# Expert first-layer weights fetched as pairs of row blocks from a host-side layout, with their semaphores and the split of the up-projection loop recounted

A Trainium2 kernel in raw Bass, reviewed for correctness before it was run.

## The reference

~~~python
import jax, jax.numpy as jnp
from jax import lax
import numpy as np
D_MODEL = 1024
BATCH = 1
SEQ = 512
DEPTH = 1
CONV_CH = D_MODEL
CONV_WIDTH = 31
HEAD_DIM = 64
N_Q_HEADS = D_MODEL // HEAD_DIM
N_KV_HEADS = N_Q_HEADS // 8
GROUP = N_Q_HEADS // N_KV_HEADS
WINDOW = 128
ROT_DIM = HEAD_DIM // 4
ROPE_THETA = 500000.0
W_CONV_COLS = 2 * CONV_CH
W_Q_COLS = N_Q_HEADS * HEAD_DIM
W_KV_COLS = N_KV_HEADS * HEAD_DIM
W_GATE_COLS = 2 * D_MODEL
IN_COLS = W_CONV_COLS + W_Q_COLS + 2 * W_KV_COLS + W_GATE_COLS
N_EXPERTS = 32
TOP_K = 4
D_EXPERT = D_MODEL
SWIGLU_LIMIT = 7.0
SWIGLU_ALPHA = 1.702
EXPERT_BLOCK = 128
RMS_EPS = 1e-5
LN_EPS = 1e-5
kernel_name = "hybrid_conformer_swa_sink_moe_block"
F32 = jnp.float32
def rms_norm(x, g):
    xf = x.astype(F32)
    y = xf * lax.rsqrt(jnp.mean(xf * xf, axis=-1, keepdims=True) + RMS_EPS)
    return (y * g.astype(F32)).astype(x.dtype)
def layer_norm(x, g, b):
    xf = x.astype(F32)
    mu = jnp.mean(xf, axis=-1, keepdims=True)
    var = jnp.mean(jnp.square(xf - mu), axis=-1, keepdims=True)
    y = (xf - mu) * lax.rsqrt(var + LN_EPS)
    return (y * g.astype(F32) + b.astype(F32)).astype(x.dtype)
def partial_rotary(x, positions):
    inv_freq = ROPE_THETA ** (-jnp.arange(0, ROT_DIM, 2, dtype=F32) / ROT_DIM)
    ang = positions.astype(F32)[..., None] * inv_freq
    cos = jnp.cos(ang)[:, :, None, :]
    sin = jnp.sin(ang)[:, :, None, :]
    xr = x[..., :ROT_DIM].astype(F32)
    x1, x2 = xr[..., : ROT_DIM // 2], xr[..., ROT_DIM // 2:]
    rot = jnp.concatenate([x1 * cos - x2 * sin, x2 * cos + x1 * sin], axis=-1)
    return jnp.concatenate([rot.astype(x.dtype), x[..., ROT_DIM:]], axis=-1)
def conformer_conv_branch(a, w_dw, b_dw, g_ln, b_ln, w_proj):
    val, gate = jnp.split(a, 2, axis=-1)
    c = val * jax.nn.sigmoid(gate)
    c = lax.conv_general_dilated(
        c, w_dw[:, None, :], window_strides=(1,),
        padding=[(CONV_WIDTH - 1, 0)],
        dimension_numbers=("NWC", "WIO", "NWC"),
        feature_group_count=CONV_CH) + b_dw
    c = layer_norm(c, g_ln, b_ln)
    c = jax.nn.silu(c)
    return c @ w_proj
def sliding_window_sink_attention(q, k, v, sinks):
    B, S = q.shape[0], q.shape[1]
    nb = S // WINDOW
    qb = q.reshape(B, nb, WINDOW, N_KV_HEADS, GROUP, HEAD_DIM)
    kb = k.reshape(B, nb, WINDOW, N_KV_HEADS, HEAD_DIM)
    vb = v.reshape(B, nb, WINDOW, N_KV_HEADS, HEAD_DIM)
    pad = jnp.zeros_like(kb[:, :1])
    kk = jnp.concatenate([jnp.concatenate([pad, kb[:, :-1]], axis=1), kb], axis=2)
    vv = jnp.concatenate([jnp.concatenate([pad, vb[:, :-1]], axis=1), vb], axis=2)
    scale = HEAD_DIM ** -0.5
    s = jnp.einsum("bnqhgd,bnkhd->bnhgqk", qb, kk, preferred_element_type=F32) * scale
    q_idx = jnp.arange(WINDOW)[:, None] + WINDOW
    k_idx = jnp.arange(2 * WINDOW)[None, :]
    rel = q_idx - k_idx
    band = (rel >= 0) & (rel < WINDOW)
    first = (jnp.arange(nb)[:, None, None] > 0) | (k_idx[None] >= WINDOW)
    mask = band[None] & first
    s = jnp.where(mask[None, :, None, None], s, -jnp.inf)
    sink = jnp.broadcast_to(sinks.astype(F32).reshape(1, 1, N_KV_HEADS, GROUP, 1, 1),
                            s.shape[:-1] + (1,))
    p = jax.nn.softmax(jnp.concatenate([s, sink], axis=-1), axis=-1)[..., :-1]
    o = jnp.einsum("bnhgqk,bnkhd->bnqhgd", p.astype(vv.dtype), vv)
    return o.reshape(B, S, N_Q_HEADS * HEAD_DIM)
def moe_ffn(u, w_router, b_router, w_mlp1, b_mlp1, w_mlp2, b_mlp2):
    B, S, D = u.shape
    t = u.reshape(-1, D)
    T = t.shape[0]
    n_assign = T * TOP_K
    logits = (t @ w_router + b_router).astype(F32)
    top_val, top_idx = lax.top_k(logits, TOP_K)
    gate = jax.nn.softmax(top_val, axis=-1)
    flat_e = top_idx.reshape(-1)
    flat_tok = jnp.arange(n_assign, dtype=jnp.int32) // TOP_K
    flat_g = gate.reshape(-1)
    order = jnp.argsort(flat_e)
    se = flat_e[order]
    counts = jnp.bincount(flat_e, length=N_EXPERTS)
    padded = (counts + EXPERT_BLOCK - 1) // EXPERT_BLOCK * EXPERT_BLOCK
    starts = jnp.cumsum(counts) - counts
    pstarts = jnp.cumsum(padded) - padded
    dest = pstarts[se] + jnp.arange(n_assign) - starts[se]
    n_blk = (n_assign + EXPERT_BLOCK - 1) // EXPERT_BLOCK + N_EXPERTS
    n_rows = n_blk * EXPERT_BLOCK
    row_tok = jnp.zeros((n_rows,), jnp.int32).at[dest].set(flat_tok[order])
    row_gate = jnp.zeros((n_rows,), F32).at[dest].set(flat_g[order])
    pends = jnp.cumsum(padded)
    blk_start = jnp.arange(n_blk) * EXPERT_BLOCK
    blk_e = jnp.minimum(jnp.sum(blk_start[:, None] >= pends[None, :], axis=1), N_EXPERTS - 1)
    xs = t[row_tok].reshape(n_blk, EXPERT_BLOCK, D)
    def expert_block(args):
        xb, e = args
        h = xb @ w_mlp1[e] + b_mlp1[e]
        glu, lin = jnp.split(h, 2, axis=-1)
        glu = jnp.minimum(glu, SWIGLU_LIMIT)
        lin = jnp.clip(lin, -SWIGLU_LIMIT, SWIGLU_LIMIT)
        a = glu * jax.nn.sigmoid(SWIGLU_ALPHA * glu) * (lin + 1)
        return a @ w_mlp2[e] + b_mlp2[e]
    ys = lax.map(expert_block, (xs, blk_e)).reshape(n_rows, D)
    out = jnp.zeros((T, D), u.dtype).at[row_tok].add(ys * row_gate[:, None].astype(ys.dtype))
    return out.reshape(B, S, D)
def setup_inputs(seed: int = 0) -> dict:
    key = jax.random.key(seed)
    ks = jax.random.split(key, 20)
    L, D, C, E, F = DEPTH, D_MODEL, CONV_CH, N_EXPERTS, D_EXPERT
    nrm = lambda k, shape, fan: jax.random.normal(k, shape, F32) * (fan ** -0.5)
    x = jax.random.normal(ks[0], (BATCH, SEQ, D), F32)
    positions = jnp.broadcast_to(jnp.arange(SEQ, dtype=jnp.int32), (BATCH, SEQ))
    return {
        "x": x,
        "positions": positions,
        "g_mix_norm": 1.0 + 0.02 * jax.random.normal(ks[1], (L, D), F32),
        "w_in": nrm(ks[2], (L, D, IN_COLS), D),
        "w_dw": nrm(ks[3], (L, CONV_WIDTH, C), CONV_WIDTH),
        "b_dw": 0.01 * jax.random.normal(ks[4], (L, C), F32),
        "g_conv_ln": 1.0 + 0.02 * jax.random.normal(ks[5], (L, C), F32),
        "b_conv_ln": 0.01 * jax.random.normal(ks[6], (L, C), F32),
        "w_conv_out": nrm(ks[7], (L, C, D), C),
        "attn_sinks": 0.5 * jax.random.normal(ks[8], (L, N_Q_HEADS), F32),
        "w_attn_out": nrm(ks[9], (L, N_Q_HEADS * HEAD_DIM, D), N_Q_HEADS * HEAD_DIM),
        "w_out": nrm(ks[10], (L, D, D), D),
        "g_ffn_norm": 1.0 + 0.02 * jax.random.normal(ks[11], (L, D), F32),
        "w_router": nrm(ks[12], (L, D, E), D),
        "b_router": 0.01 * jax.random.normal(ks[13], (L, E), F32),
        "w_mlp1": nrm(ks[14], (L, E, D, 2 * F), D),
        "b_mlp1": 0.01 * jax.random.normal(ks[15], (L, E, 2 * F), F32),
        "w_mlp2": nrm(ks[16], (L, E, F, D), F),
        "b_mlp2": 0.01 * jax.random.normal(ks[17], (L, E, D), F32),
        "g_final": 1.0 + 0.02 * jax.random.normal(ks[18], (D,), F32),
    }
def reference(x, positions, g_mix_norm, w_in, w_dw, b_dw, g_conv_ln, b_conv_ln, w_conv_out,
              attn_sinks, w_attn_out, w_out, g_ffn_norm, w_router, b_router,
              w_mlp1, b_mlp1, w_mlp2, b_mlp2, g_final):
    B, S, D = x.shape
    h = x
    split_at = np.cumsum([W_CONV_COLS, W_Q_COLS, W_KV_COLS, W_KV_COLS]).tolist()
    for l in range(DEPTH):
        u = rms_norm(h, g_mix_norm[l])
        proj = u @ w_in[l]
        a_conv, q, k, v, gates = jnp.split(proj, split_at, axis=-1)
        y_conv = conformer_conv_branch(a_conv, w_dw[l], b_dw[l], g_conv_ln[l],
                                       b_conv_ln[l], w_conv_out[l])
        q = partial_rotary(q.reshape(B, S, N_Q_HEADS, HEAD_DIM), positions)
        k = partial_rotary(k.reshape(B, S, N_KV_HEADS, HEAD_DIM), positions)
        v = v.reshape(B, S, N_KV_HEADS, HEAD_DIM)
        y_attn = sliding_window_sink_attention(q, k, v, attn_sinks[l]) @ w_attn_out[l]
        g_conv, g_attn = jnp.split(jax.nn.sigmoid(gates), 2, axis=-1)
        h = h + (g_conv * y_conv + g_attn * y_attn) @ w_out[l]
        u2 = rms_norm(h, g_ffn_norm[l])
        h = h + moe_ffn(u2, w_router[l], b_router[l], w_mlp1[l], b_mlp1[l],
                        w_mlp2[l], b_mlp2[l])
    return rms_norm(h, g_final)
_drawn_inputs = setup_inputs
def setup_inputs(seed=0):
    import zlib
    import numpy as np
    out = dict(_drawn_inputs(seed))
    spreads = {}
    factors = {'b_conv_ln': 2.803, 'attn_sinks': 5.901, 'b_mlp1': 8.0, 'b_mlp2': 8.0, 'g_final': 2.906}
    for name, (base, spread) in spreads.items():
        noise = np.random.default_rng([zlib.crc32(name.encode()), seed]).standard_normal(out[name].shape)
        drawn = base * np.exp(spread * noise) if base else spread * noise
        out[name] = __import__('jax').numpy.asarray(drawn.astype(out[name].dtype))
    for name, factor in factors.items():
        out[name] = (out[name] * factor).astype(out[name].dtype)
    return out
~~~

## The kernel before

This version passed the check below.

Parts that the change does not touch are left out, as marked.

~~~python
from contextlib import ExitStack
import numpy as np
import concourse.bass as bass
from concourse import mybir
F32 = mybir.dt.float32
F32R = mybir.dt.float32r
BF16 = mybir.dt.bfloat16
I32 = mybir.dt.int32
ALU = mybir.AluOpType
ACT = mybir.ActivationFunctionType
AX = mybir.AxisListType
P = 128
D = 1024
SEQ = 512
TT = SEQ // P
KB = D // P
TAPS = 31
HALO = TAPS - 1
CW = SEQ + HALO
HEADS = 16
KV = 2
HD = 64
WIN = 128
SCALE = HD ** -0.5
EPS = 1e-5
E = 32
TOPK = 4
CAP = 96
G = 32
NG = CAP // G
K_EACH = 5
FC = 256
LIMIT = 7.0
ALPHA = 1.702
MORE = (SEQ * TOPK) // CAP
NSLOT = 4
LIST = 3
I_MEAN, I_VAR = 10, 13
NU = 16
C_CONV, C_Q, C_KV, C_GATE, C_COUT, C_AOUT, C_WOUT, N_CHUNK = 0, 16, 24, 28, 44, 52, 60, 68
SKIP = 27
def used(n):
    return n + 1 if isinstance(n, int) and n < SKIP else n
def loads(n):
    return n // NSLOT + 1 - (n > SKIP and n % NSLOT == SKIP % NSLOT)
def upper(t, n):
    return (t.hi_early if n < C_COUT else t.hi_late)[(used(n) - 1) % 2]
K_ID, K_MEAN, K_ONE, K_ROT, K_MASK = 0, 128, 256, 384, 512
K_FREQ = K_MASK + 512
K_HALFPI = K_FREQ + 1
K_PAD = K_HALFPI + 1
K_ROW = K_PAD + NG
K_P = K_ROW + NG
K_E = K_P + 1
K_TILE = K_E + E
K_W = K_TILE + TT
B_TRI, B_ONE, B_SLOT = 0, 128, 256
HOT = NG * P + CAP
B_TOK = B_SLOT + HOT
B_W = B_TOK + TT * 3
V_DW, V_BDW, V_GLN, V_BLN, V_GMIX, V_BR = 0, 248, 256, 264, 272, 280
V_W = 281
TWO_PI = 2.0 * np.pi
PI_A = 6.28125
PI_B = float(np.floor((TWO_PI - PI_A) * 2**20) / 2**20)
PI_C = float(TWO_PI - PI_A - PI_B)
ROUND = 1.5 * 2.0**23
MASKED = -1e30
CONV_SUM = (C_KV, C_KV + 1, C_KV + 2, C_GATE + 2, C_GATE + 5, C_GATE + 9, C_GATE + I_MEAN + 1)
UNROUTED = 4096.0
NOWHERE = 1024.0
class Tensors:
# ... lines 73 to 84 left out
def at(ap3, i):
    return ap3[:, bass.ds(i, 1), :].rearrange("p a n -> p (a n)")
def halves(ap, n):
    return ap.rearrange("p (a n) -> p a n", n=n)
def rotated(t, j):
    return t.kT[:, j, WIN:] if j < KV else t.qT[:, j - KV, :]
def bias_part(x):
    return x % TT, x // TT, (0, 1, 2, 3, 6, 7, 0, 1)[x]
def gated_bias(pe, t, x):
    j, c, b = bias_part(x)
    pe.matmul(t.bank[b][:, :], t.gT[:, j, :], t.b2[:, c * SEQ:(c + 1) * SEQ], start=True, stop=True).then_inc(t.s_bias, 1)
def heads_of(ap, u):
    hp, blk = (u // 8) * 4 + (u % 2) * 2, (u // 2) % 4
    return ap[:, hp:hp + 2, blk * WIN:(blk + 1) * WIN]
def dense_half(nc, t):
    bank = t.bank
    ident = t.kf[:, K_ID:K_ID + P]
    eps = t.eps[:, 0:1]
    with nc.Block() as block:
        @block.sync
        def _(sp):
            for q in range(4):
                sp.dma_start(t.xT[:, 2 * q:2 * q + 2, :], t.d_xT[:, 2 * q:2 * q + 2, :]).then_inc(t.s_xT[q], 16)
                if q == 0:
                    sp.dma_start(t.kf[:, :], t.d_kf).then_inc(t.s_kf, 16)
            for s in range(NSLOT):
                sp.dma_start(t.wring[:, s, :], t.d_dense[s]).then_inc(t.s_w[s], 16)
            with sp.Fori(1, C_KV // NSLOT) as r:
                for s in range(NSLOT):
                    sp.wait_ge(t.s_prod, (r - 1) * NSLOT + s + 1)
                    sp.dma_start(t.wring[:, s, :], t.d_dense[bass.ds(r * NSLOT + s, 1)].rearrange("a p n -> (a p) n")).then_inc(t.s_w[s], 16)
            for n in range(C_KV, C_GATE + NSLOT):
                if n != SKIP:
                    if n - NSLOT != SKIP:
                        sp.wait_ge(t.s_prod, used(n - NSLOT))
                    sp.dma_start(t.wring[:, n % NSLOT, :], t.d_dense[n]).then_inc(t.s_w[n % NSLOT], 16)
            with sp.Fori(C_GATE // NSLOT + 1, N_CHUNK // NSLOT) as r:
                for s in range(NSLOT):
                    sp.wait_ge(t.s_prod, (r - 1) * NSLOT + s)
                    sp.dma_start(t.wring[:, s, :], t.d_dense[bass.ds(r * NSLOT + s, 1)].rearrange("a p n -> (a p) n")).then_inc(t.s_w[s], 16)
            sp.wait_ge(t.s_prod, used(C_WOUT - 1))
            sp.dma_start(t.h[:, :, :], t.d_x.rearrange("(a p) d -> p a d", p=P)).then_inc(t.s_x, 16)
            sp.wait_ge(t.s_merge, 2 * KB)
            for k in range(KB - 2):
                sp.dma_start(t.w1[:, k, :], t.d_w1[0, k * P:(k + 1) * P, :]).then_inc(t.s_w1[k], 16)
            for j in range(4):
                sp.dma_start(t.w2[:, j, :, :], t.d_w2[0, j * FC:(j + 1) * FC, :].rearrange("(a p) n -> p a n", p=P)).then_inc(t.s_w2[j], 16)
            sp.wait_ge(t.s_prod, used(N_CHUNK - 1))
            for k in range(KB - 2, KB):
                sp.dma_start(t.w1[:, k, :], t.d_w1[0, k * P:(k + 1) * P, :]).then_inc(t.s_w1[k], 16)
            for j in range(TT):
                sp.wait_ge(t.s_u2, j + 1)
                sp.dma_start(t.d_u2[j * P:(j + 1) * P, :], t.u2[:, j, :]).then_inc(t.s_u2out, 16)
            sp.wait_ge(t.s_u2out, 16 * TT)
        @block.gpsimd
        def _(pool):
            pool.memset(t.cT[:, :, 0:HALO], 0.0).then_inc(t.s_zero, 1)
            pool.memset(t.kT[:, :, 0:WIN], 0.0).then_inc(t.s_zero, 1)
            pool.memset(t.v[:, 0, :], 0.0).then_inc(t.s_zero, 1)
            def zero_rows():
                pool.wait_ge(t.s_rope, 2)
                pool.memset(t.zrow[:, :], 0.0).then_inc(t.s_zero, 1)
                pool.wait_ge(t.s_zero, 4)
                pool.dma_start(t.d_acc[SEQ:SEQ + P, :], t.zrow[:, :]).then_inc(t.s_scat, 48)
            def weight_rest(slot, hi, count):
                pool.wait_ge(t.s_whi, count)
                pool.tensor_tensor(t.wlo[:, slot, :], t.wring[:, slot, :], hi.bitcast(F32), ALU.subtract).then_inc(t.s_wlo, 1)
            def rest(x, hi, lo, k, count):
                pool.wait_ge(t.s_hi, count)
                pool.tensor_tensor(lo[:, k, :], x[:, k, :], hi[:, k, :].bitcast(F32), ALU.subtract).then_inc(t.s_lo, 1)
            def add_rows(which, rows, k):
                if k > 1:
                    pool.wait_ge(t.s_csum, which * (KB - 1) + k - 1)
                total = t.csum[:, which, :]
                pool.tensor_tensor(total, rows[:, 0, :] if k == 1 else total, rows[:, k, :], ALU.add).then_inc(t.s_csum, 1)
            def add_conv(k):
                pool.wait_ge(t.s_conv, k + 1)
                add_rows(0, t.cv, k)
            for n in range(2):
                weight_rest(n, upper(t, n), n + 1)
            for k in range(KB):
                rest(t.uT, t.u_hi, t.u_lo, k, k + 1)
            zero_rows()
            for n in range(2, NSLOT):
                weight_rest(n, upper(t, n), n + 1)
            with pool.Fori(1, C_KV // NSLOT) as r:
                for s in range(NSLOT):
                    weight_rest(s, upper(t, s), r * NSLOT + s + 1)
            for n in range(C_KV, C_COUT):
                if n != SKIP:
                    weight_rest(n % NSLOT, upper(t, n), used(n))
# ... lines 176 to 200 left out
        def _(act):
# ... lines 202 to 224 left out
            with act.Fori(0, C_Q // NSLOT) as r:
                for s in range(NSLOT):
                    act.wait_ge(t.s_prod, r * 4 + s + 1)
                    if s % 2 == 0:
                        act.activation(t.cT[:, bass.ds(r * 2 + s // 2, 1), HALO:CW].rearrange("p a n -> p (a n)"), bank[s][:, :], ACT.Copy).then_inc(t.s_evac, 1)
                    else:
                        act.activation(at(t.gates, r * 2 + s // 2 + KB), bank[s][:, :], ACT.Sigmoid).then_inc(t.s_evac, 1)
# ... lines 232 to 280 left out
            for u in range(NU):
# ... lines 282 to 289 left out
                if u == 0:
                    weight_upper((C_COUT + 1) % NSLOT, upper(t, C_COUT + 1), 16 * loads(C_COUT + 1))
                elif u % 2 and u > 1:
                    n = C_COUT + (u + 1) // 2
                    act.wait_ge(t.s_prod, used(n - 2))
# ... lines 295 to 324 left out
        def _(pe):
            def parts(out, lhs_hi, lhs_lo, rhs_hi, rhs_lo, start, stop):
                for i, (a, b) in enumerate(((lhs_hi, rhs_hi), (lhs_lo, rhs_hi), (lhs_hi, rhs_lo))):
                    mm = pe.matmul(out, a, b, start=start and i == 0, stop=stop and i == 2)
                return mm
            def product(out, s, hi, count, rhs_hi, rhs_lo, ks=range(KB), ready=False):
# ... lines 331 to 431 left out
            for k in range(KB):
# ... lines 433 to 435 left out
                for j in range(TT):
                    for c in range(2):
                        tok, col = slice(j * P, (j + 1) * P), slice(c * SEQ, (c + 1) * SEQ)
                        mm = parts(bank[2 * j + c][:, :], t.mix_hi[:, k, tok], t.mix_lo[:, k, tok], upper(t, n)[:, col], t.wlo[:, n % NSLOT, col],
                                   k == 0, k == KB - 1)
                    if k == KB - 1 and j < TT - 1:
                        mm.then_inc(t.s_rows, 1)
                mm.then_inc(t.s_prod, 1)
# ... lines 444 to 487 left out
        def _(dve):
# ... lines 489 to 512 left out
            with dve.Fori(0, KB) as i:
# ... lines 514 to 516 left out
                def tap(k):
                    return t.cT[:, bass.ds(i, 1), k:k + SEQ].rearrange("p a n -> p (a n)")
                def weight(k):
                    return t.chan[:, bass.ds(i * TAPS + V_DW + k, 1)]
                dve.wait_ge(t.s_evac, i * 2 + 2)
                conv.link(dve.tensor_tensor(tap(HALO), tap(HALO), at(t.gates, i + KB), ALU.mult), base)
                conv.add(dve.tensor_scalar(even, tap(0), weight(0), t.chan[:, bass.ds(i + V_BDW, 1)], ALU.mult, ALU.add))
                conv.add(dve.tensor_scalar(odd, tap(1), weight(1), None, ALU.mult))
                for k in range(2, TAPS):
# ... lines 526 to 592 left out
            for u in range(NU):
# ... lines 594 to 601 left out
                output_rest(u)
                if u % 2 == 0 and u:
                    gate_conv(u // 2 - 1)
            gate_conv(KB - 1)
# ... lines 606 to 685 left out
            step.link(dve.scalar_tensor_tensor(extra, isx, NOWHERE, extra, ALU.mult, ALU.add))
            step.add(dve.tensor_scalar(t.listcol[:, 1:2], t.run[:, E - 1:E], float(E), None, ALU.add))
            step.link(dve.tensor_scalar(own, own, pnum, None, ALU.add))
            step.link(dve.tensor_scalar(t.below[:, :], t.kf[:, K_E:K_E + E], own, None, ALU.is_equal))
            step.link(dve.tensor_tensor(t.below[:, :], t.below[:, :], t.cnt[:, :], ALU.mult))
            step.link(dve.tensor_reduce(own, t.below[:, :], AX.X, ALU.add))
            step.link(dve.tensor_tensor(own, own, extra, ALU.subtract))
            step.link(dve.tensor_scalar(t.listcol[:, 2:3], own, 0.0, None, ALU.max))
            dve.sem_inc(t.s_list, 1)
            dve.tensor_scalar(t.diag[:, :], ident, extra, None, ALU.mult).then_inc(t.s_diag, 1)
            dve.wait_ge(t.s_listrow, 1)
            step.link(dve.tensor_copy(t.lists[:, :], bank[7][0:1, 0:LIST * P]))
            for j in range(TT):
                step.add(dve.tensor_copy(t.bring[:, j, :, 0:3], t.kb[:, B_TOK + 3 * j:B_TOK + 3 * j + 3].unsqueeze(1).to_broadcast([P, E, 3])))
            dve.wait_ge(t.s_gate, 1)
            dve.wait_ge(t.s_gT, TT)
            step.link(dve.tensor_copy(t.bring[:, :, :, 3], t.gate[:, :, :]))
            step.link(dve.tensor_tensor(t.gate[:, :, :], t.gate[:, :, :], t.bring[:, :, :, 3], ALU.subtract))
            step.link(dve.tensor_copy(t.bring[:, :, :, 4], t.gate[:, :, :]))
            step.link(dve.tensor_tensor(t.gate[:, :, :], t.gate[:, :, :], t.bring[:, :, :, 4], ALU.subtract))
            step.link(dve.tensor_copy(t.bring[:, :, :, 5], t.gate[:, :, :]))
            dve.wait_ge(t.s_first, 1)
            dve.tensor_copy(t.first[:, :], bank[4][:, 0:P]).then_inc(t.s_efirst, 1)
def mixture(nc, t):
    bank = t.bank
    ident = t.kf[:, K_ID:K_ID + P]
    PT, PX, PY = (5, 0, 1), (3, 4), (6, 7)
    with nc.Block() as block:
        def expert_of(eng, i):
            return eng.value_load(t.lists[0:1, bass.ds(i, 1)], min_val=0, max_val=E - 1)
        def piece_count(eng):
            return eng.value_load(t.lists[0:1, P:P + 1], min_val=E, max_val=E + MORE)
        @block.sync
        def _(sp):
            n = piece_count(sp)
            sp.dma_start(t.gfin[:, :], t.d_gfin.partition_broadcast(P)).then_inc(t.s_fin, 16)
            for j in range(TT):
                sp.wait_ge(t.s_acc, TT + j + 1)
                sp.dma_start(t.d_acc[j * P:(j + 1) * P, :], t.h[:, j, :]).then_inc(t.s_accout, 16)
            with sp.Fori(1, n) as i:
                e = expert_of(sp, i)
                for k in range(KB):
                    sp.wait_ge(t.s_w1used, i * KB + (k + 1 - KB))
                    sp.dma_start(t.w1[:, k, :], t.d_w1[bass.ds(e, 1), k * P:(k + 1) * P, :].rearrange("a p n -> (a p) n")).then_inc(t.s_w1[k], 16)
                for j in range(4):
                    sp.wait_ge(t.s_w2used, i * 4 + (j - 3))
                    sp.dma_start(t.w2[:, j, :, :],
                                 t.d_w2[bass.ds(e, 1), j * FC:(j + 1) * FC, :].rearrange("e (a p) n -> p (e a) n", p=P)).then_inc(t.s_w2[j], 16)
        @block.gpsimd
        def _(pool):
            n = piece_count(pool)
            def gather():
                pool.indirect_dma_start(out=t.xg[:, :], out_offset=None, in_=t.d_u2, in_offset=bass.IndirectOffsetOnAxis(ap=t.gidx[:, 0:1], axis=0)).then_inc(t.s_gather, 16)
            pool.wait_ge(t.s_gidx, 1)
            gather()
            pool.wait_ge(t.s_accout, 16 * TT)
            with pool.Fori(0, n) as i:
                pool.wait_ge(t.s_gidx, i + 2)
                pool.wait_ge(t.s_xt, i * 2 + 2)
                pool.sem_inc(t.s_go, 1)
                gather()
                for g in range(NG):
                    pool.wait_ge(t.s_ysb, i * NG + g + 2)
                    pool.wait_ge(t.s_sidx, i + 1)
                    pool.sem_inc(t.s_go, 1)
                    pool.indirect_dma_start(out=t.d_acc4, out_offset=bass.IndirectOffsetOnAxis(ap=t.sidx[:, g:g + 1], axis=0), in_=t.ysb[:, g, :],
                                            in_offset=None, compute_op=ALU.add).then_inc(t.s_scat, 16)
            pool.wait_ge(t.s_gather, n * 16 + 16)
            pool.wait_ge(t.s_scat, n * 48 + 48)
        @block.scalar
        def _(act):
            n = piece_count(act)
            def turn(i):
                act.wait_ge(t.s_xt, i * 2 + 1)
                act.activation(t.xe[:, 0:4, :], halves(bank[PX[0]][:, 0:4 * CAP], CAP), ACT.Copy).then_inc(t.s_xe, 1)
            turn(0)
            with act.Fori(0, n) as i:
                act.wait_ge(t.s_spread, i + 1)
                act.wait_ge(t.s_hfree, i * NG + NG)
                for half in range(2):
                    act.activation(t.b1[:, half * FC:(half + 1) * FC], bank[PY[half]][:, FC:], ACT.Copy).then_inc(t.s_b1, 1)
                for g in range(NG):
                    act.wait_ge(t.s_glu, i * NG + g + 1)
                    act.activation(t.sig[:, g, :], t.hb[:, g, 0:FC], ACT.Sigmoid, scale=ALPHA).then_inc(t.s_sig, 1)
                turn(i + 1)
                act.wait_ge(t.s_scat, i * 48 + 48)
                for g in range(NG):
                    if g < NG - 1:
                        act.wait_ge(t.s_y, i * (NG - 1) + g + 1)
                    else:
                        act.wait_ge(t.s_w2used, i * 4 + 4)
                    act.activation(t.ysb[:, g, :], bank[PY[g % 2]][:, 0:FC], ACT.Copy, scale=t.sgate[:, bass.ds(i * NG + g, 1)]).then_inc(t.s_ysb, 1)
        @block.tensor
        def _(pe):
            n = piece_count(pe)
            def dispatch(i):
                e = expert_of(pe, i)
                pe.wait_ge(t.s_hot, i + 1)
                for g in range(NG):
                    for j in range(TT):
                        pe.matmul(bank[5][:, 8 * g:8 * g + 6], t.hot[:, j, g * P:(g + 1) * P], t.bring[:, j, bass.ds(e, 1), :].rearrange("p a n -> p (a n)"),
                                  start=(j == 0), stop=(j == TT - 1))
                for j in range(TT):
                    mm = pe.matmul(bank[5][0:CAP, 32:35], t.hot[:, j, NG * P:], t.bring[:, j, bass.ds(e, 1), 0:3].rearrange("p a n -> p (a n)"),
                                   start=(j == 0), stop=(j == TT - 1), tile_position=(0, 0))
                mm.then_inc(t.s_disp, 1)
            def spread_bias(i):
                pe.wait_ge(t.s_pick, i + 1)
                for half in range(2):
                    mm = pe.matmul(bank[PY[half]][:, FC:], t.pick[:, :], t.b1all[:, half * FC:(half + 1) * FC], start=True, stop=True)
                mm.then_inc(t.s_spread, 1)
            def turn(i):
                pe.wait_ge(t.s_gather, i * 16 + 16)
                for c in range(2):
                    for x in range(4):
                        k = 4 * c + x
                        mm = pe.transpose(bank[PX[c]][:, x * CAP:(x + 1) * CAP], t.xg[:, k * P:(k + 1) * P], ident[0:CAP, 0:CAP])
                    mm.then_inc(t.s_xt, 1)
            def up(k, g):
                for c in range(4):
                    cols = t.w1[:, k, :].rearrange("p (a n) -> p a n", a=2)[:, :, c * FC:(c + 1) * FC]
                    mm = pe.matmul(halves(bank[g][c * G:(c + 1) * G, :], FC), t.xe[:, k, g * G:(g + 1) * G], cols,
                                   start=(k == 0), stop=(k == KB - 1), tile_position=(0, c * G))
                return mm
            def turn_act(i, g):
                pe.wait_ge(t.s_a, i * NG + g + 1)
                for x in range(2):
                    mm = pe.transpose(bank[PT[g]][:, x * P:(x + 1) * P], t.a[:, g, x * P:(x + 1) * P], ident)
                mm.then_inc(t.s_at, 1)
            def down(i, g, last):
                pe.wait_ge(t.s_ae, i * NG + g + 2)
                pe.wait_ge(t.s_ysb, i * NG + (2 if g == 2 else 1))
                if g == 0:
                    pe.wait_ge(t.s_b1, i * 2 + 2)
                for b in range(4):
                    if g == 0:
                        pe.wait_ge(t.s_w2[b], i * 16 + 16)
                    for x in range(2):
                        for c in range(4):
                            mm = pe.matmul(bank[PY[g % 2]][c * G:(c + 1) * G, 0:FC], t.aT[:, g, x, b * G:(b + 1) * G], t.w2[:, b, x, c * FC:(c + 1) * FC],
                                           start=(b == 0 and x == 0), stop=(b == 3 and x == 1), tile_position=(0, c * G))
                    if g == last:
                        mm.then_inc(t.s_w2used, 1)
                if g < last:
                    mm.then_inc(t.s_y, 1)
            def work(i, groups):
                last = groups - 1
                for k in range(K_EACH):
                    pe.wait_ge(t.s_w1[k], i * 16 + 16)
                    for g in range(groups):
                        mm = up(k, g)
                    mm.then_inc(t.s_w1used, 1)
                    if k == 0:
                        pe.wait_ge(t.s_slots, i + 1)
                        pe.wait_ge(t.s_ysb, i * NG + 1)
                        dispatch(i + 1)
                        spread_bias(i)
                for g in range(groups):
                    for k in range(K_EACH, KB):
                        if g == 0:
                            pe.wait_ge(t.s_w1[k], i * 16 + 16)
                        mm = up(k, g)
                        if g == last:
                            mm.then_inc(t.s_w1used, 1)
                    if g < last:
                        mm.then_inc(t.s_up, 1)
                if groups < NG:
                    pe.wait_ge(t.s_w1used, i * KB + KB)
                    pe.sem_inc(t.s_up, 1)
                pe.wait_ge(t.s_slots, i + 2)
                turn_act(i, 0)
                turn(i + 1)
                turn_act(i, 1)
                down(i, 0, last)
                if groups == NG:
                    turn_act(i, 2)
                else:
                    pe.wait_ge(t.s_ae, i * NG + 3)
                    pe.sem_inc(t.s_at, 1)
                down(i, 1, last)
                if groups == NG:
                    down(i, 2, last)
                else:
                    pe.wait_ge(t.s_w2used, i * 4 + 4)
                    pe.sem_inc(t.s_y, 1)
            dispatch(0)
            for x in range(TT, 2 * TT):
                if x >= TT + 2:
                    pe.wait_ge(t.s_acc, x - TT - 1)
                gated_bias(pe, t, x)
            pe.wait_ge(t.s_acc, TT)
            turn(0)
            pe.wait_ge(t.s_acc, 2 * TT)
            with pe.Fori(0, n) as i:
                pe.wait_ge(t.s_xe, i * 2 + 2)
                pe.wait_ge(t.s_hfree, i * NG + NG)
                pe.wait_ge(t.s_ae, i * NG + 1)
                tokens = pe.value_load(t.lists[0:1, bass.ds(i + 2 * P, 1)], min_val=0, max_val=SEQ)
                with pe.If(tokens > (NG - 1) * G):
                    work(i, NG)
                with pe.Else():
                    work(i, NG - 1)
        @block.vector
        def _(dve):
            n = piece_count(dve)
            dve.sem_inc(t.s_hfree, NG)
            dve.sem_inc(t.s_ysb, 1)
            dve.sem_inc(t.s_ae, 1)
            def find(i, chain, base):
                e = expert_of(dve, i)
                for j in range(TT):
                    ins = dve.tensor_scalar(t.hot[:, j, :], t.kb[:, B_SLOT:B_SLOT + HOT], t.first[:, bass.ds(i, 1)],
                                            t.place[:, j, bass.ds(e, 1)], ALU.add, ALU.is_equal)
                    if j < TT - 1:
                        chain.add(ins)
                chain.sync(0, base)
                ins.then_inc(t.s_hot, 1)
            def slots(i, chain, base):
                dve.wait_ge(t.s_disp, i + 1)
                chain.add(dve.tensor_copy(t.slot[:, :, :], bank[5][:, 0:24].rearrange("p (a n) -> p a n", n=8)[:, :, 0:6]))
                dve.tensor_copy(t.rowf[:, 0:2], bank[5][0:CAP, 32:34]).then_inc(t.s_slots, 1)
                chain.sync(0, base)
                dve.wait_ge(t.s_slots, i + 2)
                q, r, one = (t.slot[:, :, c] for c in range(3))
                chain.add(dve.tensor_tensor(t.rowf[:, 2:3], t.rowf[:, 0:1], t.rowf[:, 1:2], ALU.add))
                chain.add(dve.tensor_tensor(q, q, r, ALU.add))
                chain.link(dve.tensor_tensor(one, one, t.kf[:, K_PAD:K_PAD + NG], ALU.mult), base)
                dve.tensor_scalar(t.gidx[:, :], t.rowf[:, 2:3], 0.25, None, ALU.mult).then_inc(t.s_gidx, 1)
                chain.add(dve.tensor_tensor(q, q, t.kf[:, K_ROW:K_ROW + NG], ALU.add))
                chain.link(dve.tensor_tensor(t.slot[:, :, 3], t.slot[:, :, 3], t.slot[:, :, 4], ALU.add), base)
                chain.link(dve.tensor_tensor(t.srow[:, bass.ds(i * NG, NG)], q, one, ALU.add), base)
                chain.link(dve.tensor_tensor(t.sgate[:, bass.ds(i * NG, NG)], t.slot[:, :, 3], t.slot[:, :, 5], ALU.add), base)
            def pick(i):
                e = expert_of(dve, i)
                dve.tensor_copy(halves(t.pick[:, :], G), t.kf[:, bass.ds(e * 4 + K_ID, 4)].unsqueeze(2).to_broadcast([P, 4, G])).then_inc(t.s_pick, 1)
            def turn(i):
                dve.wait_ge(t.s_xt, i * 2 + 2)
                dve.tensor_copy(t.xe[:, 4:8, :], halves(bank[PX[1]][:, 0:4 * CAP], CAP)).then_inc(t.s_xe, 1)
            def gated(i, g, chain, base):
                if g < NG - 1:
                    dve.wait_ge(t.s_up, i * (NG - 1) + g + 1)
                else:
                    dve.wait_ge(t.s_w1used, i * KB + KB)
                if g == 0:
                    dve.wait_ge(t.s_b1, i * 2 + 2)
                dve.tensor_tensor(t.hb[:, g, :], bank[g][:, :], t.b1[:, :], ALU.add).then_inc(t.s_hfree, 1)
                dve.wait_ge(t.s_hfree, i * NG + g + 1 + NG)
                dve.tensor_scalar(t.hb[:, g, 0:FC], t.hb[:, g, 0:FC], LIMIT, None, ALU.min).then_inc(t.s_glu, 1)
                chain.link(dve.tensor_scalar(t.hb[:, g, FC:], t.hb[:, g, FC:], LIMIT, -LIMIT, ALU.min, ALU.max), base)
                dve.wait_ge(t.s_glu, i * NG + g + 1)
                chain.link(dve.scalar_tensor_tensor(t.a[:, g, :], t.hb[:, g, FC:], 1.0, t.hb[:, g, 0:FC], ALU.add, ALU.mult), base)
            def swiglu(i, g):
                dve.wait_ge(t.s_sig, i * NG + g + 1)
                dve.tensor_tensor(t.a[:, g, :], t.a[:, g, :], t.sig[:, g, :], ALU.mult).then_inc(t.s_a, 1)
            def turned(i, g):
                dve.wait_ge(t.s_at, i * NG + g + 1)
                dve.tensor_copy(t.aT[:, g, :, :], halves(bank[PT[g]][:, 0:2 * P], P)).then_inc(t.s_ae, 1)
            pre = Chain(dve, t.s_pre)
            pick(0)
            dve.sem_inc(t.s_slots, 1)
            find(0, pre, 0)
            slots(0, pre, 0)
            for x in range(2 * TT):
                j, c, b = bias_part(x)
                half = t.h[:, j, c * SEQ:(c + 1) * SEQ]
                dve.wait_ge(t.s_bias, x + 1)
                dve.tensor_tensor(half, half, bank[b][:, :], ALU.add).then_inc(t.s_acc, 1)
            turn(0)
            STEPS = 3 + 8 + 2 * NG
            with dve.Fori(0, n) as i:
                step, base = Chain(dve, t.s_step), i * STEPS
                find(i + 1, step, base)
                slots(i + 1, step, base)
                dve.wait_ge(t.s_spread, i + 1)
                dve.sem_inc(t.s_passed, 1)
                pick(i + 1)
                dve.wait_ge(t.s_scat, i * 48 + 48)
                dve.tensor_copy(t.sidx[:, :], t.srow[:, bass.ds(i * NG, NG)]).then_inc(t.s_sidx, 1)
                for g in range(2):
                    gated(i, g, step, base)
                    swiglu(i, g)
                turned(i, 0)
                gated(i, 2, step, base)
                turn(i + 1)
# ... lines 970 to 999 left out
def build(nc, io):
    with ExitStack() as ctx:
# ... lines 1002 to 1014 left out
        t.d_b1 = io["d_b1"]
        t.d_w1 = io["d_w1"]
        t.d_w2 = io["d_w2"]
        t.out = io["out"]
        def sb(name, shape, dt=F32):
            return ctx.enter_context(nc.sbuf_tensor(name, shape, dt))
# ... lines 1021 to 1024 left out
        def sem(name):
            return ctx.enter_context(nc.semaphore(name))
        def sems(name, n):
            return [sem(f"{name}_{i}") for i in range(n)]
        t.d_acc = nc.dram_tensor("acc", (SEQ + P, D), F32, kind="Internal").ap()
        t.d_acc4 = t.d_acc.rearrange("r (c n) -> (r c) n", n=FC)
        t.d_u2 = nc.dram_tensor("u2_rows", (SEQ, D), F32, kind="Internal").ap()
        big, big_r = rounded("big", [P, 24576])
        t.w1 = big[:, 0:16384].rearrange("p (k n) -> p k n", k=KB)
        t.w2 = big[:, 16384:24576].rearrange("p (j a n) -> p j a n", j=4, a=2)
        t.qT = halves(big[:, 0:4096], SEQ)
# ... lines 1036 to 1094 left out
        t.bank = [ctx.enter_context(nc.psum_tensor(f"bank{i}", [P, 512], F32)) for i in range(8)]
# ... lines 1096 to 1159 left out
        t.s_u2out = sem("s_u2out")
        t.s_list = sem("s_list")
        t.s_listrow = sem("s_listrow")
        t.s_rows = sem("s_rows")
        t.s_xcos = sem("s_xcos")
        t.s_lna = sem("s_lna")
        t.s_accout = sem("s_accout")
        t.s_w1used = sem("s_w1used")
        t.s_w2used = sem("s_w2used")
        t.s_gather = sem("s_gather")
        t.s_gidx = sem("s_gidx")
        t.s_xt = sem("s_xt")
        t.s_ysb = sem("s_ysb")
        t.s_sidx = sem("s_sidx")
        t.s_xe = sem("s_xe")
        t.s_pick = sem("s_pick")
        t.s_b1 = sem("s_b1")
        t.s_spread = sem("s_spread")
        t.s_passed = sem("s_passed")
        t.s_glu = sem("s_glu")
        t.s_sig = sem("s_sig")
        t.s_y = sem("s_y")
        t.s_hot = sem("s_hot")
        t.s_disp = sem("s_disp")
        t.s_a = sem("s_a")
        t.s_at = sem("s_at")
        t.s_ae = sem("s_ae")
        t.s_hfree = sem("s_hfree")
        t.s_up = sem("s_up")
        t.s_slots = sem("s_slots")
        t.s_pre = sem("s_pre")
        t.s_step = sem("s_step")
        t.s_go = sem("s_go")
        t.s_fin = sem("s_fin")
        t.s_res = sem("s_res")
        t.s_out = sem("s_out")
        t.s_fss = sem("s_fss")
        t.s_froot = sem("s_froot")
        t.s_frec = sem("s_frec")
        t.s_xT = sems("s_xT", 4)
        t.s_w = sems("s_w", NSLOT)
        t.s_w1 = sems("s_w1", KB)
        t.s_w2 = sems("s_w2", 4)
        t.s_hin = sems("s_hin", TT)
        dense_half(nc, t)
        mixture(nc, t)
        finish(nc, t)
def constants():
    p = np.arange(P)
    kf = np.zeros((P, K_W), np.float32)
    kf[:, K_ID:K_ID + P] = np.eye(P)
    kf[:, K_MEAN:K_MEAN + P] = 1.0 / D
    kf[:, K_ONE:K_ONE + P] = 1.0
    rot = HD // 8
    for head in range(2):
        for d in range(rot):
            kf[head * HD + d + rot, K_ROT + head * HD + d] = -1.0
            kf[head * HD + d, K_ROT + head * HD + d + rot] = 1.0
            freq = np.float32(500000.0) ** np.float32(-2.0 * d / (2 * rot))
            kf[head * HD + d, K_FREQ] = kf[head * HD + d + rot, K_FREQ] = freq
    q, k = np.arange(WIN)[:, None] + WIN, np.arange(2 * WIN)[None, :]
    band = (q - k >= 0) & (q - k < WIN)
    kf[:, K_MASK:K_MASK + 256] = np.where(band, 0.0, MASKED)
    kf[:, K_MASK + 256:K_MASK + 512] = np.where(band & (k >= WIN), 0.0, MASKED)
    kf[:, K_HALFPI] = np.pi / 2
    tile, token = p // G, p % G
    kf[:, K_TILE:K_TILE + TT] = p[:, None] // E == np.arange(TT)
    for g in range(NG):
        pad = 4 * (SEQ + g * G + token)
        kf[:, K_PAD + g] = -pad
        kf[:, K_ROW + g] = pad + tile
    kf[:, K_P] = p
    kf[:, K_E:K_E + E] = np.arange(E)
    kb = np.zeros((P, B_W), np.float32)
    kb[:, B_TRI:B_TRI + P] = p[:, None] < p[None, :]
    kb[:, B_ONE:B_ONE + P] = 1.0
    for g in range(NG):
        kb[:, B_SLOT + g * P:B_SLOT + (g + 1) * P] = g * G + token[None, :]
    kb[:, B_SLOT + NG * P:B_SLOT + HOT] = np.arange(CAP)
    for j in range(TT):
        kb[:, B_TOK + 3 * j:B_TOK + 3 * j + 3] = np.stack([np.full(P, 4 * P * j), 4 * p, np.ones(P)], 1)
    return kf, kb
def lay_out(a):
    def blocks(w):
        n = w.shape[1] // P
        return w.reshape(KB, P, n, P).transpose(2, 1, 0, 3).reshape(n, P, KB * P)
    def by_channel(v):
        return v.reshape(KB, P).T
    w_in = a["w_in"][0]
    conv_value, conv_gate, wq, wk, wv, gates = np.split(w_in, np.cumsum([D, D, D, KV * HD, KV * HD]), axis=1)
    pairs = np.stack([blocks(conv_value), blocks(conv_gate)], 1).reshape(16, P, D)
    twice = np.concatenate([wk[:, 0:HD], wk[:, 0:HD], wk[:, HD:], wk[:, HD:]], 1)
    dense = np.concatenate([
        pairs, blocks(wq), blocks(twice), blocks(wv), np.zeros((1, P, D), np.float32), blocks(gates),
        blocks(a["w_conv_out"][0]), blocks(a["w_attn_out"][0]), a["w_out"][0].reshape(KB, P, D)])
    kf, kb = constants()
    w_dw = a["w_dw"][0].reshape(TAPS, KB, P).transpose(2, 1, 0).reshape(P, KB * TAPS)
    router_bias = np.tile(a["b_router"][0], TT).reshape(P, 1)
    chan = np.concatenate([w_dw] + [by_channel(a[x][0]) for x in ("b_dw", "g_conv_ln", "b_conv_ln", "g_mix_norm")] + [router_bias], 1)
    sinks = a["attn_sinks"][0].reshape(4, 2, 2).transpose(0, 2, 1).reshape(HEADS)
    b1 = a["b_mlp1"][0].reshape(E, 2, 4, FC).transpose(0, 2, 1, 3).reshape(4 * E, 2 * FC)
    return {
        "d_kf": kf, "d_kb": kb, "d_dense": dense, "d_chan": chan,
        "d_x": a["x"][0], "d_xT": a["x"][0].T.reshape(KB, P, SEQ).transpose(1, 0, 2),
        "d_pos": a["positions"].astype(np.int32).reshape(SEQ), "d_sinks": sinks,
        "d_wr": a["w_router"][0].reshape(KB, P, E).transpose(1, 0, 2).reshape(P, KB * E),
        "d_gffn": a["g_ffn_norm"][0], "d_gfin": a["g_final"],
        "d_b2": np.tile(a["b_mlp2"][0], (TT, 1)), "d_b1": b1,
        "d_w1": a["w_mlp1"][0], "d_w2": a["w_mlp2"][0],
    }
def kernel(**inputs):
    import concourse.bacc as bacc
    from concourse.bass_utils import run_bass_kernel_spmd as run
    arrays = {k: np.ascontiguousarray(v) for k, v in lay_out({k: np.asarray(v) for k, v in inputs.items()}).items()}
    nc = bacc.Bacc("TRN2", target_bir_lowering=False, num_devices=1)
    io = {name: nc.dram_tensor(f"in_{name}", x.shape, mybir.dt.from_np(x.dtype), kind="ExternalInput").ap() for name, x in arrays.items()}
    io["out"] = nc.dram_tensor("out_rows", (SEQ, D), F32, kind="ExternalOutput").ap()
    build(nc, io)
    r = run(nc, [{f"in_{k}": v for k, v in arrays.items()}], core_ids=[0])
    return r.results[0]["out_rows"].reshape(1, SEQ, D)
~~~

## The change

The first expert matrix is now fetched in four transfers of two 128-row blocks each, instead of eight transfers of one block. The host lays `w_mlp1` out as `(E, PAIRS, P, 2, 2*D)`, so each partition's share of a transfer is one contiguous 16 KiB run. The ready semaphores `s_w1` and the release counter `s_w1used` count pairs. `K_EACH` drops from 5 to 4 so that the boundary between the two halves of the up-projection falls between pairs.

~~~diff
--- before.py
+++ after.py
@@ -27,9 +27,10 @@
 TOPK = 4
 CAP = 96
 G = 32
 NG = CAP // G
-K_EACH = 5
+K_EACH = 4
+PAIRS = KB // 2
 FC = 256
 LIMIT = 7.0
 ALPHA = 1.702
 MORE = (SEQ * TOPK) // CAP
@@ -124,15 +125,14 @@
                     sp.dma_start(t.wring[:, s, :], t.d_dense[bass.ds(r * NSLOT + s, 1)].rearrange("a p n -> (a p) n")).then_inc(t.s_w[s], 16)
             sp.wait_ge(t.s_prod, used(C_WOUT - 1))
             sp.dma_start(t.h[:, :, :], t.d_x.rearrange("(a p) d -> p a d", p=P)).then_inc(t.s_x, 16)
             sp.wait_ge(t.s_merge, 2 * KB)
-            for k in range(KB - 2):
-                sp.dma_start(t.w1[:, k, :], t.d_w1[0, k * P:(k + 1) * P, :]).then_inc(t.s_w1[k], 16)
+            for q in range(PAIRS - 1):
+                sp.dma_start(t.w1[:, 2 * q:2 * q + 2, :], t.d_w1[0, q]).then_inc(t.s_w1[q], 16)
             for j in range(4):
                 sp.dma_start(t.w2[:, j, :, :], t.d_w2[0, j * FC:(j + 1) * FC, :].rearrange("(a p) n -> p a n", p=P)).then_inc(t.s_w2[j], 16)
             sp.wait_ge(t.s_prod, used(N_CHUNK - 1))
-            for k in range(KB - 2, KB):
-                sp.dma_start(t.w1[:, k, :], t.d_w1[0, k * P:(k + 1) * P, :]).then_inc(t.s_w1[k], 16)
+            sp.dma_start(t.w1[:, KB - 2:KB, :], t.d_w1[0, PAIRS - 1]).then_inc(t.s_w1[PAIRS - 1], 16)
             for j in range(TT):
                 sp.wait_ge(t.s_u2, j + 1)
                 sp.dma_start(t.d_u2[j * P:(j + 1) * P, :], t.u2[:, j, :]).then_inc(t.s_u2out, 16)
             sp.wait_ge(t.s_u2out, 16 * TT)
@@ -723,11 +723,11 @@
                 sp.wait_ge(t.s_acc, TT + j + 1)
                 sp.dma_start(t.d_acc[j * P:(j + 1) * P, :], t.h[:, j, :]).then_inc(t.s_accout, 16)
             with sp.Fori(1, n) as i:
                 e = expert_of(sp, i)
-                for k in range(KB):
-                    sp.wait_ge(t.s_w1used, i * KB + (k + 1 - KB))
-                    sp.dma_start(t.w1[:, k, :], t.d_w1[bass.ds(e, 1), k * P:(k + 1) * P, :].rearrange("a p n -> (a p) n")).then_inc(t.s_w1[k], 16)
+                for q in range(PAIRS):
+                    sp.wait_ge(t.s_w1used, i * PAIRS + (q + 1 - PAIRS))
+                    sp.dma_start(t.w1[:, 2 * q:2 * q + 2, :], t.d_w1[bass.ds(e, 1), q].rearrange("e p a n -> (e p) a n")).then_inc(t.s_w1[q], 16)
                 for j in range(4):
                     sp.wait_ge(t.s_w2used, i * 4 + (j - 3))
                     sp.dma_start(t.w2[:, j, :, :],
                                  t.d_w2[bass.ds(e, 1), j * FC:(j + 1) * FC, :].rearrange("e (a p) n -> p (e a) n", p=P)).then_inc(t.s_w2[j], 16)
@@ -830,28 +830,30 @@
                     mm.then_inc(t.s_y, 1)
             def work(i, groups):
                 last = groups - 1
                 for k in range(K_EACH):
-                    pe.wait_ge(t.s_w1[k], i * 16 + 16)
+                    if k % 2 == 0:
+                        pe.wait_ge(t.s_w1[k // 2], i * 16 + 16)
                     for g in range(groups):
                         mm = up(k, g)
-                    mm.then_inc(t.s_w1used, 1)
+                    if k % 2:
+                        mm.then_inc(t.s_w1used, 1)
                     if k == 0:
                         pe.wait_ge(t.s_slots, i + 1)
                         pe.wait_ge(t.s_ysb, i * NG + 1)
                         dispatch(i + 1)
                         spread_bias(i)
                 for g in range(groups):
                     for k in range(K_EACH, KB):
-                        if g == 0:
-                            pe.wait_ge(t.s_w1[k], i * 16 + 16)
+                        if g == 0 and k % 2 == 0:
+                            pe.wait_ge(t.s_w1[k // 2], i * 16 + 16)
                         mm = up(k, g)
-                        if g == last:
+                        if g == last and k % 2:
                             mm.then_inc(t.s_w1used, 1)
                     if g < last:
                         mm.then_inc(t.s_up, 1)
                 if groups < NG:
-                    pe.wait_ge(t.s_w1used, i * KB + KB)
+                    pe.wait_ge(t.s_w1used, i * PAIRS + PAIRS)
                     pe.sem_inc(t.s_up, 1)
                 pe.wait_ge(t.s_slots, i + 2)
                 turn_act(i, 0)
                 turn(i + 1)
@@ -924,9 +926,9 @@
             def gated(i, g, chain, base):
                 if g < NG - 1:
                     dve.wait_ge(t.s_up, i * (NG - 1) + g + 1)
                 else:
-                    dve.wait_ge(t.s_w1used, i * KB + KB)
+                    dve.wait_ge(t.s_w1used, i * PAIRS + PAIRS)
                 if g == 0:
                     dve.wait_ge(t.s_b1, i * 2 + 2)
                 dve.tensor_tensor(t.hb[:, g, :], bank[g][:, :], t.b1[:, :], ALU.add).then_inc(t.s_hfree, 1)
                 dve.wait_ge(t.s_hfree, i * NG + g + 1 + NG)
@@ -1197,9 +1199,9 @@
         t.s_froot = sem("s_froot")
         t.s_frec = sem("s_frec")
         t.s_xT = sems("s_xT", 4)
         t.s_w = sems("s_w", NSLOT)
-        t.s_w1 = sems("s_w1", KB)
+        t.s_w1 = sems("s_w1", PAIRS)
         t.s_w2 = sems("s_w2", 4)
         t.s_hin = sems("s_hin", TT)
         dense_half(nc, t)
         mixture(nc, t)
@@ -1264,9 +1266,9 @@
         "d_pos": a["positions"].astype(np.int32).reshape(SEQ), "d_sinks": sinks,
         "d_wr": a["w_router"][0].reshape(KB, P, E).transpose(1, 0, 2).reshape(P, KB * E),
         "d_gffn": a["g_ffn_norm"][0], "d_gfin": a["g_final"],
         "d_b2": np.tile(a["b_mlp2"][0], (TT, 1)), "d_b1": b1,
-        "d_w1": a["w_mlp1"][0], "d_w2": a["w_mlp2"][0],
+        "d_w1": a["w_mlp1"][0].reshape(E, PAIRS, 2, P, 2 * D).transpose(0, 1, 3, 2, 4), "d_w2": a["w_mlp2"][0],
     }
 def kernel(**inputs):
     import concourse.bacc as bacc
     from concourse.bass_utils import run_bass_kernel_spmd as run
~~~

## The check

The check is the build for the chip, then a run in the instruction-level simulator with its race detector on. The run must end, and the outputs must be finite and agree with the reference within bounds. The ways it can end:

A. it passes
B. a data race: two accesses to the same memory (SBUF, PSUM or DRAM) that nothing orders, a PSUM bank conflict among them
C. a semaphore race: a wait that different increments can meet, or an increment or clear that is not ordered with a wait and can change what the wait sees
D. deadlock or hang: instructions wait on each other for ever, whether the build finds the cycle, the simulator stops, or the run times out
E. NaN or inf turns up in an output or on the way
F. wrong values: finite, but they differ from the reference by more than the check allows
G. a read of memory that was never written or still holds another tile's data, or an access out of bounds
H. the build refuses the kernel: no space, an operand or instruction that the hardware rules do not allow, or a check of the builder such as low-precision accumulation
I. the chip stops the program with an error

## The review, before the run

The risk lies in three places: the recounted `s_w1used`, the coarser release of `t.w1`, and the new five-dimensional source.

**Layout.** `reshape(E, PAIRS, 2, P, 2 * D).transpose(0, 1, 3, 2, 4)` gives element `[e,q,p,a,n] = w[e, (2q+a)*128+p, n]`. The destination `t.w1[:, 2*q:2*q+2, :]` puts it at block `k = 2q+a`, partition `p`. `up(k, g)` reads `t.w1[:, k, :]`, so it sees the same numbers as before. `np.ascontiguousarray` in `kernel` makes the transposed view dense before its shape is declared.

**Access patterns.** `t.d_w1[0, q]` is `[128, 2, 2048]`, equal to the destination. `t.d_w1[bass.ds(e, 1), q]` is `[1, 128, 2, 2048]`, and `"e p a n -> (e p) a n"` folds a size-one dimension. The old `"a p n -> (a p) n"` on a row slice folded a size-one dimension with the same kind of stride mismatch, and it passed. An integer index beside a dynamic slice already occurs in `t.place[:, j, bass.ds(e, 1)]`. The dtype pair is unchanged. A 16 KiB row over 128 partitions is far below the 65,535-descriptor limit in the Trainium skill's page "DMA: Bandwidth & Descriptors".

**`s_w1[q]`.** The dense phase adds 16 to each of the four: `q` 0 to 2 in the loop, then `PAIRS - 1` alone. SP trips 1 to n-1 add 16 each. PE waits for `i * 16 + 16` at k = 0, 2, 4, 6, on indices 0, 1, 2, 3. Odd k is covered by the even k before it. No wait on a single-block index is left in the code shown. The next load into a pair starts only after that pair's release, so two loads never count on one semaphore at once.

**`s_w1used`.** The first loop increments at k = 1 and 3. The second increments at k = 5 and 7 when `g == last`. That is four per trip, in pair order, for `groups` 3 and 2 alike. SP waits for `i * PAIRS + (q + 1 - PAIRS)`: trip 1 asks for 1, 2, 3, 4, and trip 2 asks for 5 to 8. `gated(i, 2)` and the two-group branch both wait for `i * PAIRS + PAIRS`, which is the k = 7 increment of trip i.

**Overwriting `t.w1`.** Pair 0 is released by the last matmul at k = 1. All k = 0 matmuls precede it on PE, with `dispatch` and `spread_bias` in between. The Trainium skill's page "TensorE: Matmul & The Clock Gate" says matmuls start and end in program order. The old code relied on the same order across groups and column tiles. Pair 2 is released at k = 5 of the last group, after every group has used blocks 4 and 5.

**Overlay in `big`.** Pairs 0 to 2 fill columns 0 to 12287 after `s_merge`. Pair 3 fills 12288 to 16383 after `s_prod`. These are the same regions behind the same waits as the old `range(KB - 2)` and `range(KB - 2, KB)`.

**PSUM.** Groups keep banks 0, 1, 2 with `start=(k == 0)` and `stop=(k == KB - 1)`. Moving k = 4 into the second loop keeps each bank's accumulation order, so rounding is unchanged. `s_up` still gets two increments per trip. No matmul carries both `s_up` and `s_w1used`, since one needs `g < last` and the other `g == last`. The guards on reusing banks 0, 1 and 5 (`s_a`) and 6 and 7 (`s_ysb`, `s_b1`) are untouched.

**Deadlock.** Trip i of SP needs only releases from trip i-1. Inside `work`, PE releases pair 0 after waiting for pair 0's load, `s_slots`, `s_ysb`, `s_hot` and `s_pick`, and these are met by work already under way. The SP order of w1 then w2 is kept. The larger first transfer only delays the start.

**Least trusted.** The dynamic slice on a five-dimensional DRAM tensor followed by an integer index is the only form that is new to the builder. The nearest uses in this kernel make a refusal unlikely.

Chances: A 93%, B 1.5%, C 1%, D 1%, E 0.3%, F 1%, G 0.5%, H 1.5%, I 0.2%.

Forecast: A.

## The result

The version passed the check. It also gave the right result on a Trainium2 chip.

## Which parts matter

Each of these was run through the same check:

- the change without its part at lines 128 to 134 (from `for k in range(KB - 2):`) of the kernel before: was refused by the build ("IndexError: slice (Some(0), Some(128), None) for dimension 1 is out of range [0, 4] for [32, 4, 128, 2, 2048] /   line 1280, in kernel: build(nc, io) /   line 1207, in build: dense_half(nc, t)")
- the change without its part at lines 727 to 837 (from `for k in range(KB):`) of the kernel before: was refused by the build ("IndexError: slice (Some(0), Some(128), None) for dimension 1 is out of range [0, 4] for [32, 4, 128, 2, 2048] /   line 1277, in kernel: build(nc, io) /   line 1205, in build: mixture(nc, t)")
- the change without its part at lines 853 to 928 (from `pe.wait_ge(t.s_w1used, i * KB + KB)`) of the kernel before: deadlocked ("DeadlockException: Deadlock detected! / simulate(): machine quiescent with 11 timeline(s) still parked — deadlock: /   core 0 I-4473: parked on SemWait { wait: SyncWait { sync_type: semaphore, id: 176, ant_name: Some("s_ysb"), wait_mode: sem_ge_reg, wait_value: None, wait_reg: Some("Pool_tmp_4469") }, receive_overhead_ns: 8 }")

## Why

The shape of `d_w1`, the number of transfers per trip, the count in `s_w1used` and `K_EACH` changed together. Of the three runs with a part left out, two failed on the shape and one on the count; none isolates the number of transfers.

**Shape.** The host now gives `[32, 4, 128, 2, 2048]`. Leaving the old slices in the dense half or in `mixture` was refused with "slice (Some(0), Some(128), None) for dimension 1 is out of range [0, 4]". These old slices were caught at build because rows 0 to 128 do not fit the new dimension 1, which has size 4. The order inside the layout is a different matter: a plain `reshape(E, PAIRS, P, 2, 2 * D)` without the transpose has the same shape, so the new slices would be in range, but it puts row `256*q + 2*p + a` at `[e, q, p, a]` and the numbers would be wrong (not run). `transpose(0, 1, 3, 2, 4)` puts `w[e, (2q+a)*128+p, n]` at `[e, q, p, a, n]`, and the destination `t.w1[:, 2 * q:2 * q + 2, :]` puts that at block `k = 2q + a`, which `up(k, g)` reads.

**Release count.** The first loop increments `s_w1used` at k = 1 and 3, and the second at k = 5 and 7 under `if g == last and k % 2:`. That is four per trip in both branches. SP asks for 1 to 4 in trip 1 and 5 to 8 in trip 2.

The readers at the end of a trip ask for `i * PAIRS + PAIRS`. The run that kept the old `i * KB + KB` deadlocked. By the code, trip 0 then has four releases against a wait for eight:

- With three groups, DVE comes first to `gated(0, 2)` and stops at that wait. Its `s_glu` increment comes after it, and ACT's third turn of the `s_glu` loop waits for that increment.
- ACT's first `s_ysb` increment of the trip comes later in ACT's code. Pool's wait for `s_ysb` at g = 0 needs it, so Pool parks. This agrees with the one line printed.
- With two groups, PE itself stops at the old wait, before its `pe.sem_inc(t.s_up, 1)`.

The message names only one of eleven parked timelines, so which branch trip 0 took is not shown.

**Overwriting a pair.** SP may refill pair q only after its release. The release sits on the odd block, so the even block has been read too. In the second loop each group reads blocks 4 to 7 again, so the release must be that of the last group. Releasing at even k, or in group 0, would let a transfer write blocks that PE still reads (not run).

**Ready count.** `s_w1[q]` gains 16 in the dense half and 16 in each SP trip from 1. PE waits for `i * 16 + 16` at the even k of each pair, before any read of the pair. The page "DMA: Bandwidth & Descriptors" of the Trainium skill warns that two transfers in flight on one semaphore can satisfy a wait early. Here that cannot happen: the next load of pair q waits for a release that lies behind PE's wait for the previous load.

**`K_EACH`.** Moving it to 4 puts the boundary between pairs. By reading, 5 would also keep these waits and releases in order: k = 4 would wait for the pair in the first loop, and k = 5 of the last group would release it in the second. This was not run.

**Not settled.** No run isolates the `K_EACH` change, the order of axes in the layout or the odd-k releases. No timing is shown, so nothing here says whether four larger transfers are faster than eight.

## On a chip

The result already states that this version was right on a Trainium2 chip, which covers what was run there. Other inputs, for instance those that use the two branches of `work` differently, stay open. Speed is open: no timing of the pair transfers is printed. This rests on the stated result and the code; no skill page measures this transfer.

## The review in hindsight

The forecast was right. What decided it was the `s_w1used` step: "That is four per trip, in pair order, for `groups` 3 and 2 alike", followed by the check that `gated(i, 2)` and the two-group branch both ask for `i * PAIRS + PAIRS`. The run that kept the old form of those waits deadlocked, so this count was a place where the change could break.

The layout step was also checked where the build could not help, by working out the element at `[e,q,p,a,n]` and carrying it to block `k = 2q+a`.

One point stayed open, and the review named it itself. The place trusted least was the dynamic slice followed by an integer index, and the precedent quoted, `t.place[:, j, bass.ds(e, 1)]`, has the integer before the dynamic slice, so it did not fully cover the new form. The passing build closed that point, and the review's argument did not.

## What to carry to other kernels

When transfers are merged, the semaphore that releases their buffer counts fewer events, so search for every wait on it, including waits on other engines that use it as an end-of-trip mark. Here, keeping the old target in those waits deadlocked the kernel. The old slices of the source tensor were refused by the build in both halves because they ran out of range, but a count left behind was caught only when the kernel ran. Check too that no wait on a semaphore shared by two transfers in flight asks for less than their total, since their increments can satisfy such a wait early.
